# A change to a kernel

A Trainium2 kernel in raw Bass. Each change is traced through the code before it is run; then its result is given, and at the end why.

## The inputs

From the reference program:

~~~python
D_MODEL = 2048
BATCH = 1
SEQ = 256
DEPTH = 1
N_META = 16
SB_HEADS = 8
SB_HEAD_DIM = D_MODEL // 16
SB_WIDTH = SB_HEADS * SB_HEAD_DIM
POOL_WINDOWS = (2, 4, 8, 16)
POOL_GROUPS = len(POOL_WINDOWS)
POOL_WIDTH = D_MODEL // 2
POOL_GROUP_DIM = POOL_WIDTH // POOL_GROUPS
Q_BLOCK = 128
RMS_EPS = 1e-6
IN_SIZES = (SB_WIDTH, SB_WIDTH, SB_WIDTH, SB_WIDTH, POOL_WIDTH, POOL_WIDTH, D_MODEL, D_MODEL)
IN_COLS = sum(IN_SIZES)
CHUNK = 64
RET_HEADS = 8
RET_DK = D_MODEL // 16
RET_DV = D_MODEL // RET_HEADS
GDN_HEADS = 16
GDN_DK = D_MODEL // GDN_HEADS
GDN_DV = D_MODEL // GDN_HEADS
CONV_K = 4
XATTN_HEADS = 4
XATTN_DH = D_MODEL // XATTN_HEADS
MEM_TOKENS = 256
D_FF = 4 * D_MODEL
ROPE_THETA = 10000.0
NORM_EPS = 1e-6
GDN_QKV = 2 * GDN_HEADS * GDN_DK + GDN_HEADS * GDN_DV
IN_SPLITS = (RET_HEADS * RET_DK, RET_HEADS * RET_DK, RET_HEADS * RET_DV, RET_HEADS * RET_DV,
             GDN_QKV, GDN_HEADS, GDN_HEADS, GDN_HEADS * GDN_DV, D_MODEL, D_MODEL)
def setup_inputs(seed=0):
    out = dict(first_inputs(seed))
    for name, value in second_inputs(seed + 1).items():
        if name != "x":
            out[name + "_2"] = value
    return out
def setup_inputs(seed=0):
    import zlib
    import numpy as np
    out = dict(_drawn_inputs(seed))
    spreads = {}
    factors = {'norm_gain': 4.155,
     'norm_mix_g_2': 3.348,
     'ret_gn_g_2': 8.0,
     'gdn_norm_g_2': 8.0,
     'norm_x_g_2': 8.0,
     'norm_mem_g_2': 8.0,
     'norm_ffn_g_2': 13.912,
     'norm_final_g_2': 7.729}
    for name, (base, spread) in spreads.items():
        noise = np.random.default_rng([zlib.crc32(name.encode()), seed]).standard_normal(out[name].shape)
        drawn = base * np.exp(spread * noise) if base else spread * noise
        out[name] = jnp.asarray(drawn.astype(out[name].dtype))
    for name, factor in factors.items():
        out[name] = (out[name] * factor).astype(out[name].dtype)
    return out
~~~

## The kernel

This version passes the check below. Parts that the changes do not touch are left out, as marked.

~~~python
import numpy as np
import concourse.bass as bass
from concourse import mybir
ALU = mybir.AluOpType
ACT = mybir.ActivationFunctionType
F32 = mybir.dt.float32
F32R = mybir.dt.float32r
I32 = mybir.dt.int32
P = P_ = 128
D = 2048
NT = 16
T = 256
META = 16
L = T + META
UNIT = 2048
PI = float(np.pi)
def pairs():
    out = []
    def add(tag, i, src, c0, nu=2, r0=0, kt=8, nc=256):
        out.append((tag, i, src, r0, c0, nu, kt, nc))
# ... lines 21 to 24 left out
    for n, tag in enumerate("qkv"):
# ... lines 26 to 37 left out
    for h in range(4):
        add("rq", h, "w_in_2", 256 * h)
        add("rk", h, "w_in_2", 1024 + 256 * h)
        add("rv", h, "w_in_2", 2048 + 512 * h, nu=4, kt=4, nc=512)
        add("rg", h, "w_in_2", 4096 + 512 * h, nu=4, kt=4, nc=512)
        add("gta", h, "w_in_2", 14368 + 512 * h, nu=4, kt=4, nc=512)
    add("gab", 0, "w_in_2", 12288, nu=1, kt=16, nc=32)
    for h in range(8):
# ... lines 46 to 48 left out
        if h % 2 == 0:
            add("gz", h // 2, "w_in_2", 12320 + 512 * (h // 2), nu=4, kt=4, nc=512)
        else:
            add("gtb", h // 2, "w_in_2", 16416 + 512 * (h // 2), nu=4, kt=4, nc=512)
    for j in range(8):
        add("mk", j, "w_xkv_2", 256 * j)
    for j in range(4):
        add("mv", j, "w_xkv_2", 2048 + 512 * j, nu=4, kt=4, nc=512)
# ... lines 57 to 62 left out
    for b in range(8):
        for j in range(4):
            add("f1", (b, j), "w_ff1_2", 1024 * b + 256 * j)
        for j in range(4):
            add("f2", (b, j), "w_ff2_2", 512 * j, nu=2, r0=1024 * b, kt=4, nc=512)
# ... lines 68 to 78 left out
TURNS = {("u", 0), ("rq", 0), ("mk", 0), ("wo2", 0), ("xq", 0), ("xo", 0), ("f1", (0, 0))}
# ... lines 80 to 91 left out
def constants():
# ... lines 93 to 121 left out
    return c, dec.reshape(P, 8 * 384)
# ... lines 123 to 144 left out
RAW, SPL = 3, 3
COLS = [(0, 256, 0), (256, 400, 112), (400, 416, 240)]
def make_plan():
    P = Plan()
# ... lines 149 to 152 left out
    P.units, P.pairs = units, []
# ... lines 154 to 166 left out
    def lo_to(n):
        while done["lo"] < min(n, 2 * len(units)):
            j, k = divmod(done["lo"], 2)
# ... lines 170 to 183 left out
    def begin(kind, tag, ready):
        t, idx, src, r0, c0, nu, kt, nc = order[done["pair"]]
# ... lines 186 to 188 left out
        P.pairs.append({"kind": kind, "tag": tag, "idx": idx, "nu": nu, "kt": kt, "nc": nc, "bank": bank, "freed": freed, "ready": ready})
        return P.pairs[-1]
    def unit(half=False, hooks={}, lazy=False, first=None, last=None, ahead=False, late=False, handed=False):
        j = done["unit"]
        done["unit"] += 1
        lo_to(2 * (j + SPL - 1))
        hi_to(j + SPL)
# ... lines 196 to 200 left out
        if half:
            slot()
        if not handed:
            lo_to(2 * (j + SPL) - 1)
        add("mm", (j, 1))
        if first:
            first()
        if last and not late:
            last()
        if ahead:
            hi_to(j + 1 + SPL)
        slot()
        if last and late:
            old = list(tasks)
            last()
            for g in tasks[len(old):]:
                next(g)
        if not lazy:
            lo_to(2 * (j + SPL))
# ... lines 220 to 222 left out
    def pair(kind, tag, ready, evac, half=False, lazy=False, hooks={}, defer=False, ahead=False, late=False, handed=None):
        p = begin(kind, tag, ready)
        full = done["unit"] + p["nu"]
        def read():
            name, value = evac(tag, p["idx"], p["bank"], full)
            main.free(p["bank"], name, value)
        for k in range(p["nu"]):
            end = k == p["nu"] - 1
            unit(half, hooks, lazy and end, read_late if k == 0 else None, (lambda: waiting.append(read)) if end and defer else read if end else None, ahead, late, k == handed)
    def turns(kind, two, ready, half=False, hooks={}):
        ps = [(begin(kind, tag, ready), evac) for tag, evac in two]
        full = done["unit"] + 3
        def read(n):
            def f():
                p, evac = ps[n]
                name, value = evac(p["tag"], p["idx"], p["bank"], full + n)
                main.free(p["bank"], name, value)
            return f
        for k in range(4):
            unit(half, hooks, first=read_late if k == 0 else None, last=read(k - 2) if k > 1 else None)
    def evac(stage, idx, b, full, by="ev", **more):
        s = 0 if stage in ("u", "k", "v", "gab", "res", "rv", "rg", "gta", "gz", "gtb") else up("sum")
        return add(stage, idx, b=b, full=full, sum=s, ev=up(by), **more)
    def emptied(r):
        return ("sum", r["sum"]) if r["sum"] else ("ev", r["ev"])
    first, ready1 = [], [None] * NT
# ... lines 249 to 265 left out
    for pi in range(2):
        t, idx, src, _, c0, nu, kt, nc = order[pi]
        first.append(main.take()[0])
        P.pairs.append({"kind": "W", "tag": t, "idx": idx, "nu": nu, "kt": kt, "nc": nc, "bank": first[pi], "freed": None, "ready": phase1})
# ... lines 270 to 295 left out
    P.sum0 = up("nrm_vec")
# ... lines 297 to 301 left out
    add("ucopy", 0, b=first[0], full=3, c=up("ucopy"))
    main.free(first[0], "ucopy", 1)
# ... lines 304 to 307 left out
    def first_rows():
        evac("u", 0, first[0], 3, pool=up("pooled"))
    def second_read():
        name, value = emptied(evac("u", 1, first[1], 4, pool=up("pooled")))
        main.free(first[1], name, value)
# ... lines 313 to 403 left out
    P.pu_end = done["unit"]
# ... lines 405 to 428 left out
    P.layer1 = P.n["a_lo"]
    phase2 = ("a_lo", [at["a2", k // 2]["lo"] for k in range(NT)])
    late = []
    def nrm(name, k, first, twice=False):
        t, tf = tmp.take() if not first else (None, None)
        r = add("nrm", (name, k), t=t, tf=tf, x=P.xlast.get(k), sq=up("nrm_act", 2 if twice else 1), s=0 if first else up("nrm_vec"))
        if not first:
# ... lines 436 to 444 left out
    P.xlast = {}
    def ev_res(stage, names):
        def f(tag, idx, bs, full):
            j = idx[1] if isinstance(idx, tuple) else idx
            r = evac("res", (stage, idx), bs, full, j=j, before=P.xlast.get(j))
# ... lines 450 to 470 left out
    def early(stage, res, last, keys):
        def f():
            for k in keys:
                add(stage, k, used=last, res=res, hi=up("a_hi"), lo=up("a_lo"))
        return {(last, 0): f}
# ... lines 476 to 492 left out
    def second_half(stage, res, keys, then=None):
        keys, used = list(keys), done["unit"]
        def f(part):
            def g():
                for k in keys[part::2]:
                    add(stage, k, used=used, **res, hi=up("a_hi"), lo=up("a_lo"))
                if then and not part:
# ... lines 500 to 509 left out
        P.mixed = up("nrm_vec")
# ... lines 511 to 516 left out
        P.mix_ready = r["r"]
        yield
        finish("tok", "token")
        P.tok_ready = at["fin", "tok"]["r"]
# ... lines 521 to 527 left out
    P.xn = {}
# ... lines 529 to 535 left out
        for _ in range(4):
# ... lines 537 to 577 left out
    def g_ret(h):
# ... lines 579 to 587 left out
        b1, f1 = side.take()
        r = add("rav", h, b=(b0, b1), bf=(f0, f1), full=up("ret_pe"), v=up("ret_vec", 8), a=up("ret_act", 2))
# ... lines 590 to 609 left out
    for h in range(4):
        if h == 0:
            turns("T", (("rq", ev_rqk(0)), ("rk", ev_rqk(1))), phase3, half=True, hooks=hooks3)
# ... lines 613 to 624 left out
    pair("G", "gab", phase3, ev_gab, half=True)
    P.cacc, P.used = None, {}
# ... lines 627 to 661 left out
        P.cacc = ("cnv_pe", r["full"])
# ... lines 663 to 674 left out
    def g_gdn(h):
        b1, f1 = side.take()
        b2, f2 = side.take()
        r = add("g_dec", h, b1=b1, f1=f1, b2=b2, f2=f2, p1=up("gdn_pe"), p2=up("gdn_pe"), a1=up("gdn_vec"), a2=up("gdn_vec"),
# ... lines 679 to 696 left out
        for d in (2, 4, 8, 16, 32):
            b1, f1 = side.take()
            r = add("g_up", (h, d), x=x, b1=b1, f1=f1, p1=up("gdn_pe"), c=up("gdn_vec", 2), v=up("gdn_vec") if d == 4 else 0)
# ... lines 700 to 711 left out
            b2, f2 = side.take()
            r = add("g_down", (h, d), c=c, b2=b2, f2=f2, p2=up("gdn_pe"), xd=up("gdn_act", 2), n=up("gdn_vec", 2 if d < 32 else 1))
# ... lines 714 to 718 left out
        b1, f1 = side.take()
        r = add("g_up64", h, x=x, b1=b1, f1=f1, p1=up("gdn_pe"), c=up("gdn_vec"))
# ... lines 721 to 723 left out
        b2, f2 = side.take()
        r = add("g_down64", h, c=c, b2=b2, f2=f2, p2=up("gdn_pe"), x=up("gdn_vec"))
# ... lines 726 to 728 left out
        for t_ in range(2):
            b1, f1 = side.take()
            r = add("g_v", (h, t_), b=b1, bf=f1, p=up("gdn_pe"), v=up("gdn_vec"))
            side.free(b1, "gdn_vec", r["v"])
            yield
            b2, f2 = side.take()
            r = add("g_o", (h, t_), b=b2, bf=f2, p=up("gdn_pe"), y=0 if t_ else up("gdn_vec", 2), o=up("gdn_vec"))
# ... lines 736 to 748 left out
        b1, f1 = side.take()
        r = add("g_tr", h, b=b1, bf=f1, p=up("gdn_pe"), m=up("gdn_m"))
# ... lines 751 to 756 left out
    for h in range(8):
        pair("T", "dq", phase3, ev_conv(0), half=True, ahead=h > 0, late=h > 0)
        pair("T", "dk", phase3, ev_conv(1), half=True, ahead=h > 0, late=h > 0)
        pair("T", "dv", phase3, ev_conv(2), half=True, ahead=h > 0, late=h > 0, handed=0 if h else None)
        if h % 2 == 0:
            pair("N", "gz", phase3, ev_gz, half=True, ahead=h > 0)
# ... lines 763 to 777 left out
        def ev_gtb(tag, h_, bs, full):
            if h_ == 3:
                memn(range(4, 8), done["unit"])
            return ev_gtb_all(tag, h_, bs, full)
        pair("N", "gtb", phase3, ev_gtb, half=True, ahead=0 < h < 7, lazy=h == 7, hooks=first_mem if h == 7 else {})
# ... lines 783 to 791 left out
    turns("T", (("mk", ev_plain("mk")), ("mk", ev_plain("mk"))), phase4, half=True, hooks=hooks4)
    for j in range(2, 8):
        pair("T", "mk", phase4, ev_plain("mk"), half=True)
# ... lines 795 to 837 left out
    turns("T", (("xq", ev_xq), ("xq", ev_xq)), phase6, half=True, hooks=hooks6)
    for j in range(2, 8):
        pair("T", "xq", phase6, ev_xq, half=True, hooks=hooks_for(j == 7, "a6", None, range(4)))
    P.xq_end = done["unit"]
# ... lines 842 to 845 left out
    turns("T", (("xo", ev_xo), ("xo", ev_xo)), phase7, half=True)
    for j in range(2, 8):
        pair("T", "xo", phase7, ev_xo, half=True, lazy=j == 7, hooks=hooks_for(j == 7, "a7", "xo", range(8)))
    P.xo_end = done["unit"]
# ... lines 850 to 852 left out
    P.b_end = None
# ... lines 854 to 863 left out
    def ev_f2(tag, i, bs, full):
        r = add("f2", i, b=bs, full=full, ev=up("fadd", 2))
# ... lines 866 to 872 left out
    def ev_f1(tag, i, bs, full):
        t, tf = tmp.take()
        r = evac("f1", i, bs, full, t=t, tf=tf, a=up("f_act"), hi=up("b_hi"), lo=up("b_lo"), b_end=P.b_end)
# ... lines 876 to 880 left out
    for b in range(8):
        if b == 0:
            turns("T", (("f1", ev_f1), ("f1", ev_f1)), phase8, half=True, hooks=hooks8)
        for j in range(2 if b == 0 else 0, 4):
            pair("T", "f1", phase8, ev_f1)
        phase_b = ("b_lo", [at["f1", (b, k // 2)]["lo"] for k in range(8)])
        if b == 7:
            add("tables", 0)
        for j in range(4 if b < 7 else 3):
            rest = {(len(units) - 3, 0): all_weights} if (b, j) == (7, 2) else {}
            pair("N", "f2", phase_b, ev_f2, hooks=rest)
        P.b_end = done["unit"]
    last, u = begin("N", "f2", phase_b), done["unit"]
    P.split = (u, u + 1)
    done["unit"] += 2
    def last_sum(m):
        add("mm", (u, m))
        add("mm", (u + 1, m))
    def last_add(m):
        t, t2 = tmp.take(), tmp.take()
        x = add("f2m", m, b=last["bank"], x=up("fadd"))
        add("fsqm", m, t=t[0], tf=t[1], x=x["x"], s=up("fsq"))
        add("fxgm", m, t=t2[0], tf=t2[1], x=x["x"], g=up("fxg"))
        return t2[0]
    def last_factor(m):
        add("fin5", m, s=up("nrm_vec"), w=up("nrm_vec"), a=up("nrm_act", 2), r=up("nrm_vec", 3))
    def last_out(by, j, m, t=None):
        add("out", (j, m), by=by, t=t, v=up("out_" + by))
    def last_store(by, j, n, m):
        add("store", (j, n, m), by=by, v=P.n["out_" + by])
    last_sum(0)
    t0 = last_add(0)
    last_factor(0)
    last_sum(1)
    last_out("act", 0, 0)
    t1 = last_add(1)
    last_out("vec", 3, 0, t0)
    last_out("act", 1, 0)
    last_store("act", 0, 2, 0)
    last_out("vec", 2, 0)
    last_store("vec", 2, 2, 0)
    last_factor(1)
    last_out("vec", 3, 1, t1)
    last_store("vec", 3, 1, 1)
    last_out("act", 0, 1)
    last_store("act", 0, 1, 1)
    for j in (1, 2):
        last_out("vec", j, 1)
# ... lines 929 to 934 stand in the diff
    sems = {}
    def S(name):
        if name not in sems:
            sems[name] = nc.alloc_semaphore("s_" + name)
        return sems[name]
    base = (nc.sbuf_base + 63) // 64 * 64
    end = nc.sbuf_usable_end
    made = [0]
    def place(off, shape, dt=F32, name=None):
        made[0] += 1
        return nc.alloc_sbuf_tensor_at(name or f"t{made[0]}", shape, dt, offset=off)
    class Arena:
        def __init__(self, off):
            self.off = off
        def get(self, shape, dt=F32, name=None):
            n = 4
            for s in shape[1:]:
                n *= s
            o = self.off
            self.off = o + (n + 63) // 64 * 64
            assert self.off <= end, ("arena", shape, self.off - end)
# ... lines 956 to 963 stand in the diff
    AL = AA[:, :].rearrange("p (k s n) -> p k s n", s=2, n=L)
    AT = AA[:, 0:2 * NT * T].rearrange("p (k s n) -> p k s n", s=2, n=T)
    X = ar.get([P_, NT, T], F32, "X")
    con_off = ar.off
    con = ar.get([P_, NCON], F32, "con")
    vec = ar.get([P_, NVEC], F32, "vec")
    tmps, tmps_r = [], []
    for i in range(4):
        o = ar.off
        tmps.append(ar.get([P_, 512], F32, f"tmp{i}"))
        tmps_r.append(place(o, [P_, 512], F32R))
    ar.off += (A_off - ar.off) % 256
    boff = ar.off
    BB = ar.get([P_, 8, 2, T], F32R, "BB")
    q0 = ar.off
    qT = ar.get([P_, 8, T], name="qT")
    kT = ar.get([P_, 8 * L + 112], name="kT")
    v = ar.get([P_, 3, 1024], name="v")
    Macc_end = ar.off + 4 * NT * T
    Macc = ar.get([P_, NT, T], name="Macc")
    spb = [ar.get([P_, 416], name=f"sp{i}") for i in range(3)]
    ab = [ar.get([P_, 416], name=f"att{i}") for i in range(2)]
    r0 = ar.get([P_, L], name="r0")
    vst = place(Macc_end, [P_, 2 * L + 112], name="vst")
    ar = Arena(q0)
    hs = ar.get([P_, NT, L], name="hs")
    ub = [ar.get([P_, L], name=f"ub{i}") for i in range(2)]
    pa = [ar.get([P_, 2, L], name=f"pa{i}") for i in range(2)]
    pooled = ar.get([P_, 8, T], name="pooled")
    gpool = ar.get([P_, 8, T], name="gpool")
    poolw = ar.get([P_, 8, 256], name="poolw")
    ar = Arena(boff)
    acc0 = ar.get([P_, 2 * L], name="acc0")
    sq0 = [ar.get([P_, 2 * L], name=f"sq{i}") for i in range(2)]
    ar = Arena(boff)
    Macc2 = ar.get([P_, NT, T], name="Mixed")
    la = ar.get([P_, 2, 16], name="la")
# ... lines 1001 to 1028 left out
    ar = Arena(ret_at)
# ... lines 1030 to 1038 left out
    ar = Arena(mark)
# ... lines 1040 to 1042 left out
        return ar.get(list(shape), name=name)
# ... lines 1044 to 1063 left out
    gz.append(ar.get([P_, 512], name="gz_1"))
# ... lines 1065 to 1071 left out
    vpc = [place(o, [P_, 2, 256], name=f"vpc{n}") for n, o in enumerate(vpos)]
    ar = Arena(rest_at)
# ... lines 1074 to 1079 left out
    ar = Arena(set1_at)
# ... lines 1081 to 1086 left out
    ar = Arena(vpos[0])
# ... lines 1088 to 1092 left out
    double = [nc.alloc_psum_tensor(f"double{i}", [P_, 1024], F32) for i in range(2)]
    bank = {i: nc.alloc_psum_tensor(f"bank{i}", [P_, 512], F32) for i in range(2, 6)}
    def C(name):
        o, n = CON[name]
        return con[:, o:o + n]
    def V(name, i, n=1):
        o = VEC[name][0]
        return vec[:, o + i:o + i + n]
    def two(x):
        return x.rearrange("p (a b) -> p a b", a=2)
    def flat(x):
        return x.rearrange("p a b -> p (a b)")
    def f2(x):
        return x[:, :, :].rearrange("p a b -> p (a b)")
    def four(x):
        return x.rearrange("p (a t) b -> p a t b", t=2)
    def bk(b):
        return bank[b][:, :].rearrange("p (a b) -> p a b", a=4)
    def bh(b):
        return bank[b][:, 0:256].rearrange("p (a b) -> p a b", a=4)
    def bc(name):
        return C(name).unsqueeze(1).broadcast_to([P_, 4, CON[name][1]])
    def by_block(x, d):
        return x.rearrange("p (b e) -> p b e", e=d)
    def odd(x, d):
        return x.rearrange("p (b two e) -> p b two e", two=2, e=d)[:, :, 1, :]
    def odds(x, d):
        return x.rearrange("p k (b two e) -> p k b two e", two=2, e=d)[:, :, :, 1, :]
    def col(x, h):
        return x[:, :, 2 * h:2 * h + 2].rearrange("p t h -> p h t").unsqueeze(3).broadcast_to([P_, 2, 2, 128])
    def X2(j):
        return flat(X[:, 2 * j:2 * j + 2, :])
    def half_of(j, k):
        w = units[j][2] * units[j][3] // 2
        return slice(k * w, (k + 1) * w)
    def A2(t, j):
        return AT[:, 2 * j:2 * j + 2, t, :]
    def XT2(j, m):
# ... lines 1131 to 1136 stand in the diff
        return whi[j % SPL][:, o:o + UNIT]
    def lo_of(j):
        o = set_off(j)[1]
        return wlo[j % SPL][:, o:o + UNIT]
    def halves(r):
        return [double[r["b"]][:, m * 512:(m + 1) * 512] for m in range(2)]
    rx = r0[:, META:L].unsqueeze(1).broadcast_to([P_, 2, T])
    c2 = cosb[:, :].unsqueeze(1).broadcast_to([P_, 2, T])
    s2 = sinb[:, :].unsqueeze(1).broadcast_to([P_, 2, T])
    SC = float(512 ** -0.5)
    HS = [k // 2 for k in range(8)] + [4] * 4 + [5] * 4
    HS_AT = [(0, 2), (2, 4), (4, 6), (6, 8), (8, 12), (12, 16)]
    TOKEN = {"mem": (fmem, "nm"), "tok": (ftok, "n2")}
    ROW = {"n1": rs1, "n3": rs, "n4": rs}
    RET_END = P.n["ret_m"]
    gdn_end = at["g_tr", 7]["m"]
    def tensor_program(q):
        asked = {}
        def free(f):
            if f:
                q.wait_ge(S(f[0]), f[1])
        def ones_sum(r, src, n):
            q.matmul(bank[r["b"]][:, 0:n], C("ones"), src, start=True, stop=True, skip_group_check=True).then_inc(S("nrm_pe"), 1)
        def mm_group(out, lhsT, rhs, start=True, stop=True):
            return q.matmul(out, lhsT, rhs, start=start, stop=stop, skip_group_check=True)
        def transpose(out, in_, ident=None):
            return q.transpose(out, in_, C("ident") if ident is None else ident)
        def operand(pr, a):
            if pr["ready"][0] == "b_lo":
                return BB[:, a, :, :]
            if pr["kind"] == "W":
                return AL[:, a, :, :]
# ... lines 1169 to 1174 stand in the diff
            pr = P.pairs[pi]
            kind, out = pr["kind"], double[pr["bank"]]
            if k == 0 and half == 0:
                free(pr["freed"])
            if j < 2:
                q.wait_ge(S("first_lo"), 2 * j + half + 1)
            else:
                q.wait_ge(S("w_lo"), 2 * j + half + 1)
            split = j in P.split
            if split:
                q.wait_ge(S("w_lo"), 2 * j + 2)
            wh = hi_of(j)[:, 0:kt * nc_].rearrange("p (t c) -> p t c", t=kt)
            wl = lo_of(j)[:, 0:kt * nc_].rearrange("p (t c) -> p t c", t=kt)
            for i in range(kt) if split else range(half * kt // 2, (half + 1) * kt // 2):
                a = k * kt + i
                name, ready = pr["ready"]
                if j < 2 and i % 4 == 2:
                    q.wait_ge(S("w_lo"), 2 * j + half + 1)
                if asked.get(name, 0) < ready[a]:
                    asked[name] = ready[a]
                    q.wait_ge(S(name), ready[a])
                both = operand(pr, a)
                hh, hl = both[:, 0, :], both[:, 1, :]
                first, last = k == 0 and i == 0, k == pr["nu"] - 1 and i == kt - 1
                for m in (half,) if split else range(1 if kind == "G" else 2):
                    cs = slice(m * 128, (m + 1) * 128)
                    if kind == "W":
                        o = out[:, m * 512:m * 512 + L]
                        mm_group(o, wh[:, i, cs], hh, start=first, stop=False)
# ... lines 1204 to 1213 stand in the diff
                        ins = mm_group(out[0:n, m * 512:m * 512 + T], wl[:, i, c], hh, start=False, stop=last)
            if split and k:
                ins.then_inc(S("last"), 1)
            elif half == 1:
                ins.then_inc(S("w_used"), 1)
        def s_r0s(_, r):
            free(r["bf"])
            q.wait_ge(S("ld_con"), 16)
            q.wait_ge(S("nrm_vec"), P.sum0)
            ones_sum(r, acc0[:, 0:L], L)
        def s_mix(g, r):
            free(r["bf"])
            q.wait_ge(S("ld_pw"), 16)
            q.wait_ge(S("pooled"), at["u", g]["pool"])
            for m in range(2):
                for k in range(2):
                    ins = mm_group(bank[r["b"]][:, m * T:(m + 1) * T], poolw[:, 2 * g + k, m * 128:(m + 1) * 128],
                                   pooled[:, 2 * g + k, :], start=m == 0 and k == 0, stop=k == 1)
            ins.then_inc(S("mix_pe"), 1)
        def s_vtr(h, r):
            free(r["bf"])
            q.wait_ge(S("pad"), 2)
            q.wait_ge(S("ev"), at["v", h // 2]["ev"])
            for k in range(3):
                o = h % 2 * L + k * 128
                ins = transpose(bank[r["b"]][:, k * 128:(k + 1) * 128], vst[:, o:o + 128])
            ins.then_inc(S("vtr_pe"), 1)
        def s_att_z(h, r):
            free(r["bf"])
            q.wait_ge(S("pad"), 1)
            q.wait_ge(S("ev"), at["k", min(h + 1, 7) // 2]["ev"])
            for k, (lo, hi, c) in enumerate(COLS):
                ins = mm_group(bank[r["b"]][:, lo:hi], kT[:, h * L + k * 128:h * L + (k + 1) * 128], qT[:, h, c:T], start=k == 0, stop=k == 2)
            ins.then_inc(S("att_pe"), 1)
        def s_att_e(h, r):
            q.wait_ge(S("att_pool"), at["att_z", h]["spc"])
            sp = spb[h % 3]
            for k, (lo, hi, c) in enumerate(COLS):
                for k2 in range(k, 3):
                    lo2, hi2, c2_ = COLS[k2]
                    ins = mm_group(bank[r["b"]][:, lo + c2_ - c:hi], C("ntri") if k2 == k else C("nones"), sp[:, lo2:hi2],
                                   start=False, stop=k2 == 2)
            ins.then_inc(S("att_pe"), 1)
        def s_att_o(h, r):
# ... lines 1258 to 1260 left out
            for k, (lo, hi, c) in enumerate(COLS):
                ins = mm_group(bank[r["b"]][:, c:T], v[:, k, h * 128:(h + 1) * 128], ab[h % 2][:, lo:hi], start=k == 0, stop=k == 2)
            ins.then_inc(S("att_pe"), 1)
        def s_fin(name, r):
# ... lines 1265 to 1268 left out
            else:
                src = TOKEN[name][1]
                q.wait_ge(S("nrm_vec"), P.mixed if name == "tok" else at["fold", src]["s"])
                for k in range(2):
                    ins = mm_group(bank[r["b"]][:, k:k + 1], acc[src][:, k * 128:(k + 1) * 128], C("ones")[:, 0:1])
# ... lines 1274 to 1284 left out
        def s_gab2(_, r):
            free(r["bf"])
            q.wait_ge(S("gab_vec"), at["gab1", 0]["v"])
            for k in range(2):
                mm_group(bank[r["b"]][:, k * 16:(k + 1) * 16], C("upto"), la[:, k, :])
            ins = mm_group(bank[r["b"]][:, 32:48], C("beyond"), la[:, 0, :])
            ins.then_inc(S("gab_pe"), 1)
        def s_rsc(key, r):
# ... lines 1293 to 1295 left out
            mm_group(bank[r["b"]][:, 0:256], rr[1][:, e, 0:128], rr[0][:, e, :])
            mm_group(bank[r["b"]][:, 256:384], rr[1][:, e, 128:256], rr[0][:, e, 128:256]).then_inc(S("ret_pe"), 1)
        def s_rav(h, r):
# ... lines 1299 to 1303 left out
            for e in range(2):
                b, cs = bank[r["b"][e]], slice(e * 256, (e + 1) * 256)
                mm_group(b[:, 0:256], ST[:, e, 0:128], V_[:, 0, cs])
                mm_group(b[:, 256:512], ST[:, e, 128:256], V_[:, 0, cs], start=True, stop=False)
                ins = mm_group(b[:, 256:512], ST[:, e, 256:384], V_[:, 1, cs], start=False, stop=True)
# ... lines 1309 to 1317 left out
        def s_cvn(key, r):
# ... lines 1319 to 1321 left out
            mm_group(bank[r["b"]][:, :], ones_r[:, :], cacc_r[:, :], start=True, stop=False)
            q.wait_ge(S("cnv_vec"), at["cvl", key]["lo"])
            mm_group(bank[r["b"]][:, :], ones_r[:, :], tmps_r[r["t"]][:, :], start=False, stop=True).then_inc(S("cnv_pe"), 1)
# ... lines 1325 to 1327 left out
        def s_g_dec(h, r):
            hd = [2 * h, 2 * h, 2 * h + 1, 2 * h + 1]
            k_ = qkv[1]
            free(r["f1"])
            q.wait_ge(S("gab_vec"), at["gab1", 0]["v"])
            for k in range(4):
                ins = mm_group(bank[r["b1"]][:, k * 128:(k + 1) * 128], la[:, k % 2, hd[k]:hd[k] + 1].broadcast_to([P_, 128]), C("upto"))
            ins.then_inc(S("gdn_pe"), 1)
            free(r["f2"])
            got("k", h)
            for k in range(4):
                ins = mm_group(bank[r["b2"]][:, k * 128:(k + 1) * 128], k_[:, k, :], k_[:, k, :])
            ins.then_inc(S("gdn_pe"), 1)
        def s_g_mat(h, r):
            free(r["f3"])
            got("q", h)
            for k in range(4):
                ins = mm_group(bank[r["b3"]][:, k * 128:(k + 1) * 128], qkv[1][:, k, :], qkv[0][:, k, :])
            ins.then_inc(S("gdn_pe"), 1)
        def s_g_x(h, r):
            free(r["bf"])
            for n, x in ((0, qkv[1]), (1, qkv[0])):
                for g in range(2):
                    ins = mm_group(bank[r["b"]][:, (2 * n + g) * 128:(2 * n + g + 1) * 128], qkv[1][:, 2 * g, :], x[:, 2 * g + 1, :])
            ins.then_inc(S("gdn_pe"), 1)
        def s_g_up(key, r):
            h, d = key
            free(r["f1"])
            q.wait_ge(S(r["x"][0]), r["x"][1])
            for k in range(4):
                ins = mm_group(by_block(bank[r["b1"]][EARLY, k * 64:(k + 1) * 64], d), Mc[h % 2][:, k, :], odd(TT_[h % 2][:, k, :], d))
            ins.then_inc(S("gdn_pe"), 1)
        def s_g_down(key, r):
            free(r["f2"])
            q.wait_ge(S("gdn_vec"), r["c"])
            for k in range(4):
                ins = mm_group(bank[r["b2"]][EARLY, k * 64:(k + 1) * 64], Td[:, k, :], Cm[:, k, :])
# ... lines 1365 to 1371 left out
        def s_g_up64(h, r):
            s = h % 2
            free(r["f1"])
            q.wait_ge(S(r["x"][0]), r["x"][1])
            for k in range(4):
                ins = mm_group(bank[r["b1"]][EARLY, k * 64:(k + 1) * 64], Mf[s][LATE, k, EARLY], TT_[s][LATE, k, LATE])
            ins.then_inc(S("gdn_pe"), 1)
        def s_g_down64(h, r):
            free(r["f2"])
            q.wait_ge(S("gdn_vec"), r["c"])
            for k in range(4):
                ins = mm_group(bank[r["b2"]][EARLY, k * 64:(k + 1) * 64], Td[EARLY, k, :], Ce[EARLY, k, :])
            ins.then_inc(S("gdn_pe"), 1)
        def s_g_v(key, r):
# ... lines 1386 to 1389 left out
            for g in range(2):
                ins = mm_group(bank[r["b"]][:, g * 128:(g + 1) * 128], TT_[h % 2][:, 2 * g + t_, :], vb[h % 2][:, 2 * g + t_, :])
            ins.then_inc(S("gdn_pe"), 1)
        def s_g_o(key, r):
# ... lines 1394 to 1397 left out
            if not t_:
                for g in range(2):
                    mm_group(b[:, 256 + g * 128:256 + (g + 1) * 128], cross[s][:, g, :], U[:, g, :])
            for g in range(2):
                o = b[:, g * 128:(g + 1) * 128]
                if t_:
                    mm_group(o, cross[s][:, 2 + g, :], U[:, g, :], start=True, stop=False)
                ins = mm_group(o, qkt[s][:, 2 * g + t_, :], U[:, 2 * t_ + g, :], start=not t_, stop=True)
# ... lines 1406 to 1417 left out
        def s_x_s(h, r):
# ... lines 1419 to 1421 left out
            for n in range(2):
                for k in range(4):
                    ins = mm_group(bank[r["b"]][:, n * T:(n + 1) * T], qx[h % 2][:, k, n * 128:(n + 1) * 128],
# ... lines 1425 to 1433 left out
        def s_x_o(key, r):
# ... lines 1435 to 1438 left out
            for e in range(2):
                k = 2 * d + e
                for mt in range(2):
                    ins = mm_group(bank[r["b"]][:, e * T:(e + 1) * T], vpc[2 * h + k // 2][:, mt, (k % 2) * 128:(k % 2 + 1) * 128],
# ... lines 1443 to 1457 left out
        for _ in range(6):
            mm_group(bank[2][:, 0:256], tmps[0][:, 0:128], tmps[0][:, 0:256])
        for stage, key in P.steps:
            if stage == "mm":
                mm(key)
            elif stage in own:
                own[stage](key, at[stage, key])
    def scalar_program(q):
# ... lines 1466 to 1468 left out
        def s_hi(key, r):
            j, k = key
            q.wait_ge(S(f"raw{j % RAW}"), 16 * (j // RAW + (1 if j % RAW == 2 else 0)))
            if j >= SPL:
                q.wait_ge(S("w_used"), j - SPL + 1)
            c = half_of(j, k)
            q.activation(hi_of(j)[:, c], raw[j % RAW][:, c], ACT.Copy).then_inc(S("w_hi"), 1)
        def s_hi0(key, r):
            j, n = key
            q.wait_ge(S(f"first{4 * j + n}"), 16)
            c = slice(512 * n, 512 * (n + 1))
            q.activation(hi_of(j)[:, c], raw[j][:, c], ACT.Copy).then_inc(S("w_hi" if n % 2 else "first_hi"), 1)
# ... lines 1481 to 1495 left out
        def s_sq0(j, r):
# ... lines 1497 to 1499 left out
            q.activation(dst[:, :], flat(hs[:, 2 * j:2 * j + 2, :]), ACT.Square).then_inc(S("nrm_act"), 1)
# ... lines 1501 to 1507 left out
        def s_gp(j, r):
            free(r["tf"])
            q.wait_ge(S("ev"), r["ev"])
            q.activation(tmps[r["t"]][:, :], flat(gpool[:, 2 * j:2 * j + 2, :]), ACT.Sigmoid).then_inc(S("sig"), 1)
# ... lines 1512 to 1549 left out
        def s_nrm(key, r):
            name, k = key
            free(r["tf"])
            if name == "nm":
                q.wait_ge(S("ld_mem"), 16)
                src = flat(Mm[:, 2 * k:2 * k + 2, :])
            else:
                q.wait_ge(S("ev"), r["x"])
                src = X2(k)
            if r["t"] is not None:
                dst = tmps[r["t"]]
            else:
# ... lines 1562 to 1564 left out
                elif name == "n3":
# ... lines 1566 to 1568 left out
            if name == "n2":
                for m in range(2):
                    q.activation(dst[:, m * T:(m + 1) * T], src[:, m * T:(m + 1) * T], ACT.Square,
                                 scale=V("final_gain", 2 * k + m)).then_inc(S("nrm_act"), 1)
            else:
                q.activation(dst[:, :], src, ACT.Square).then_inc(S("nrm_act"), 1)
# ... lines 1575 to 1640 left out
        def s_cvs(key, r):
# ... lines 1642 to 1644 left out
            q.activation(tmps[r["t"]][:, :], f2(cacc), ACT.Sigmoid).then_inc(S("cnv_act"), 1)
        def s_cvq(key, r):
            q.wait_ge(S("cnv_vec"), r["z"])
            s = tmps[r["t"]][:, :]
            q.activation(s, f2(qkv[key[1]]), ACT.Square).then_inc(S("cnv_act"), 1)
# ... lines 1650 to 1655 left out
        def s_g_dec(h, r):
# ... lines 1657 to 1660 left out
            q.activation(f2(dE), f2(dM), ACT.Exp).then_inc(S("gdn_act"), 1)
# ... lines 1662 to 1664 left out
        def s_g_down(key, r):
            h, d = key
            q.wait_ge(S("gdn_pe"), r["p2"])
            for n, x in enumerate(HALF):
# ... lines 1669 to 1710 left out
        def s_f1(i, r):
# ... lines 1712 to 1715 left out
            if r["b_end"] is not None:
# ... lines 1717 to 1747 left out
        own = {"xt": s_xt, "tables": s_tables, "fsq": s_fsq, "fsqm": s_fsqm, "fin5": s_fin5, "out": s_out, "store": s_store, "hi": s_hi, "hi0": s_hi0, "ucopy": s_ucopy, "load_vec": s_load_vec, "a1": s_a1, "sq0": s_sq0, "r0": s_r0, "gp": s_gp, "mix": s_mix, "att_z": s_att_z, "att_e": s_att_e,
# ... lines 1749 to 1754 left out
               "a6": s_a6, "f1": s_f1}
# ... lines 1756 to 1761 left out
    def vector_program(q):
# ... lines 1763 to 1777 left out
        def summed(out, r):
            both = double[r["b"]][:, :].rearrange("p (m x t) -> p m t x", m=2, x=2)
            q.reduce_sum(out, both, mybir.AxisListType.X).then_inc(S("sum"), 1)
            q.wait_ge(S("sum"), r["sum"])
        def s_lo(key, r):
# ... lines 1783 to 1785 left out
            tt(lo_of(j)[:, c], raw[j % RAW][:, c], hi_of(j)[:, c].bitcast(F32), ALU.subtract).then_inc(S("w_lo"), 1)
        def s_lo0(key, r):
# ... lines 1788 to 1790 left out
            tt(lo_of(j)[:, c], raw[j][:, c], hi_of(j)[:, c].bitcast(F32), ALU.subtract).then_inc(S("w_lo" if n % 2 else "first_lo"), 1)
# ... lines 1792 to 1815 left out
        def s_u(g, r):
# ... lines 1817 to 1826 left out
            src, n, k, lo = [ub[0], ub[1]], 1, 0, 0
            src = [x[:, :] for x in src]
            while n < 2 << g:
                lo += n
                for m in range(2):
                    ins = tt(pa[k % 2][:, m, lo:L], src[m][:, lo:L], src[m][:, lo - n:L - n], ALU.add)
# ... lines 1833 to 1835 left out
                src = [pa[k % 2][:, m, :] for m in range(2)]
                n, k = 2 * n, k + 1
            for m in range(2):
                ins = stt(pooled[:, 2 * g + m, :], src[m][:, META:L], 1.0 / (2 << g), ub[m][:, META:L], ALU.mult, ALU.subtract)
            ins.then_inc(S("pooled"), 1)
        def s_gp(j, r):
            full(r)
            g = flat(gpool[:, 2 * j:2 * j + 2, :])
# ... lines 1844 to 1901 left out
        def s_pu(j, r):
# ... lines 1903 to 1905 left out
            m = flat(Macc[:, 2 * j:2 * j + 2, :])
            tt(m, m, tmps[r["t"]][:, :], ALU.mult).then_inc(S("ev"), 1)
        def s_ga(j, r):
# ... lines 1909 to 1917 left out
            tt(x, x, flat(qT[:, 2 * j:2 * j + 2, :]), ALU.mult).then_inc(S("ga_x"), 1)
            b_lo(j, r)
        def s_au(j, r):
# ... lines 1921 to 1927 left out
            m = flat(Macc[:, 2 * j:2 * j + 2, :])
            tt(m, m, x, ALU.add).then_inc(S("merged"), 1)
        def split_low(src):
            def f(j, r):
                q.wait_ge(S("a_hi"), r["hi"])
                tt(A2(1, j), src(j), A2(0, j).bitcast(F32), ALU.subtract).then_inc(S("a_lo"), 1)
# ... lines 1934 to 1942 left out
        def s_res(key, r):
# ... lines 1944 to 1950 left out
            elif stage == "xo":
# ... lines 1952 to 1987 left out
        def s_trig(n, r):
# ... lines 1989 to 2005 left out
            elif n == 1:
                for i, c in enumerate((C1, C2, C3)):
# ... lines 2008 to 2020 left out
        def s_gab(_, r):
# ... lines 2022 to 2024 left out
            both = double[r["b"]][0:32, 0:2 * T].rearrange("p (x t) -> p t x", x=2)
            q.reduce_sum(tmps[r["t"]][0:32, 0:T], both, mybir.AxisListType.X).then_inc(S("gab_sum"), 1)
# ... lines 2027 to 2041 left out
        def ev_rqk(n):
            def f(h, r):
# ... lines 2044 to 2046 left out
                elif h >= 2:
# ... lines 2048 to 2062 left out
        def by_token(out, r):
            for m, x in enumerate(halves(r)):
                ins = ts1(out(m), x, ftok[:, m:m + 1], ALU.mult)
            ins.then_inc(S("ev"), 1)
        def gate_on(gate, last, stage):
            def f(h, r):
                if last:
                    q.wait_ge(S("gated"), at[last, h]["g"])
# ... lines 2071 to 2155 left out
        def s_cvv(h, r):
# ... lines 2157 to 2159 left out
            tt(f2(qkv[2]), f2(cacc), tmps[r["t"]][:, :], ALU.mult).then_inc(S("cnv_vec"), 1)
        def s_cvq(key, r):
# ... lines 2162 to 2165 left out
            tt(f2(qkv[n]), f2(cacc), tmps[r["t"]][:, :], ALU.mult).then_inc(S("cnv_vec"), 1)
# ... lines 2167 to 2169 left out
        def s_cvy(key, r):
            q.wait_ge(S("cnv_act"), at["cvn", key]["a"])
            x = f2(qkv[key[1]])
# ... lines 2173 to 2178 left out
        def s_g_dec(h, r):
# ... lines 2180 to 2185 left out
            stt(f2(dM), f2(dM), -1.0, f2(dM), ALU.mult, ALU.min).then_inc(S("gdn_vec"), 1)
# ... lines 2187 to 2220 left out
        def s_g_up(key, r):
# ... lines 2222 to 2224 left out
            for n, x in enumerate(HALF):
# ... lines 2226 to 2247 left out
        def s_g_v(key, r):
# ... lines 2249 to 2252 left out
            q.tensor_copy(flat(U[:, 2 * t_:2 * t_ + 2, :]), bank[r["b"]][:, 0:256]).then_inc(S("gdn_vec"), 1)
# ... lines 2254 to 2273 left out
        def s_g_tr(h, r):
            q.wait_ge(S("gdn_pe"), r["p"])
            m = flat(Macc2[:, 2 * h:2 * h + 2, :])
# ... lines 2277 to 2320 left out
        def s_x_t(h, r):
            q.wait_ge(S("xat_pe"), r["full"])
            q.tensor_copy(f2(pT), bank[r["b"]][:, :]).then_inc(S("xat_vec"), 1)
        def s_x_o(key, r):
# ... lines 2325 to 2328 left out
            q.tensor_copy(flat(Mx[:, 4 * h + 2 * d:4 * h + 2 * d + 2, :]), bank[r["b"]][:, :]).then_inc(S("xat_vec"), 1)
# ... lines 2330 to 2337 left out
        def s_f2(i, r):
            b, j = i
            if b:
                q.wait_ge(S("fadd"), at["f2", (b - 1, j)]["ev"])
# ... lines 2342 to 2351 left out
        def s_f2m(m, r):
            q.wait_ge(S("fadd"), at["f2", (6, 3)]["ev"])
            q.wait_ge(S("last"), m + 1)
# ... lines 2355 to 2373 left out
        def s_out(key, r):
            if r["by"] == "vec":
# ... lines 2376 to 2378 left out
                src = XT2(j, m) if j < 3 else tmps[r["t"]][:, :]
                ts1(XT2(j, m), src, rs5[:, m:m + 1], ALU.mult).then_inc(S("out_vec"), 1)
        own = {"lo": s_lo, "lo0": s_lo0, "a1": s_a1, "sq0": s_sq0, "fold0": s_fold0, "r0": s_r0, "u": s_u, "gp": s_gp, "mix": s_mix, "q": s_q,
# ... lines 2382 to 2394 left out
               "x_t": s_x_t, "x_o": s_x_o, "f1": s_f1, "f2": s_f2, "fxg": s_fxg, "f2m": s_f2m, "fxgm": s_fxgm, "fin5": s_fin5, "out": s_out}
# ... lines 2396 to 2398 left out
    def gpsimd_program(q):
# ... lines 2400 to 2407 left out
        for stage, key in P.steps:
# ... lines 2409 to 2413 left out
            elif stage == "pad_v":
                q.wait_ge(S("b_lo"), at["mix", 3]["lo"])
                q.memset(vst[:, 2 * L:2 * L + 112], 0.0).then_inc(S("pad"), 1)
            elif stage == "att_z":
                q.wait_ge(S("att_sp"), r["sp"])
                causal(spb[key % 3])
            elif stage == "att_e":
                q.wait_ge(S("att_act"), r["a"])
                causal(ab[key % 2])
            elif stage == "begin2":
                q.wait_ge(S("a_lo"), P.layer1)
                q.dma_start(pi32[:, :], A["pos"]).then_inc(S("ld_pos"), 16)
                q.dma_start(f2(dec), A["dec"]).then_inc(S("ld_dec"), 16)
                q.dma_start(Mm[:, :, :], A["memT"]).then_inc(S("ld_mem"), 16)
            elif stage == "rshift":
# ... lines 2429 to 2431 left out
                x, y = f2(rqk[h % 2][n]), tmps[r["t"]]
# ... lines 2433 to 2436 left out
            elif stage == "g_nrm":
# ... lines 2438 to 2443 left out
            elif stage == "g_clear":
                q.wait_ge(S("gdn_pe"), at["g_v", (key, 1)]["p"])
                q.memset(TT_[key % 2][EARLY, :, LATE], 0.0).then_inc(S("cleared"), 1)
            elif stage == "begin_gdn":
# ... lines 2448 to 2451 left out
    def sync_program(q):
        def s_load(j, r):
# ... lines 2454 to 2456 left out
            q.dma_start(raw[j % RAW][:, 0:w], A["wall"][j, :, 0:w]).then_inc(S(f"raw{j % RAW}"), 16)
        def s_load0(key, r):
            j, n = key
            c = slice(512 * n, 512 * (n + 1))
            q.dma_start(raw[j][:, c], A["wall"][j, :, c]).then_inc(S(f"first{4 * j + n}"), 16)
# ... lines 2462 to 2469 left out
        def s_load_mb(n, r):
# ... lines 2471 to 2474 left out
            q.dma_start(mblk[n][:, :], flat(A["memT"][:, 2 * n:2 * n + 2, :])).then_inc(S(f"mb{n}"), 16)
# ... lines 2476 to 2478 left out
        def s_store(key, r):
            j, n, m = key
            if m and r["by"] == "act":
                return
            c = slice(512 * j, 512 * (j + n))
            q.wait_ge(S("out_" + r["by"]), r["v"])
            q.dma_start(A["out"][:, m, c], XT[:, m, c]).then_inc(S("stored"), 16)
        own = {"load": s_load, "load0": s_load0, "load_hs": s_load_hs, "load_con": s_load_con, "load_rest": s_load_rest, "load_mb": s_load_mb, "load_fg": s_load_fg, "store": s_store}
        for stage, key in P.steps:
            if stage in own:
                own[stage](key, at.get((stage, key)))
        q.wait_ge(S("stored"), 16 * 6)
    with nc.Block() as block:
        @block.tensor
        def _(q):
            tensor_program(q)
        @block.scalar
        def _(q):
            scalar_program(q)
        @block.vector
        def _(q):
            vector_program(q)
        @block.gpsimd
        def _(q):
            gpsimd_program(q)
        @block.sync
        def _(q):
            sync_program(q)
def feature_major(a):
    n, d = a.shape
    return np.ascontiguousarray(a.reshape(n, d // P, P).transpose(2, 1, 0))
def columns(a):
    return a.reshape(-1, P).T
def layout(inputs):
    g = {k: np.asarray(v) for k, v in inputs.items()}
    order = pairs()
    wall = np.zeros((sum(p[5] for p in order), P, UNIT), np.float32)
# ... lines 2516 to 2522 stand in the diff
        vec[:, o:o + m] = v
    for name in ("norm_gain", "final_gain", "norm_mix_g_2", "norm_x_g_2", "norm_mem_g_2", "norm_ffn_g_2", "norm_final_g_2",
                 "pool_scale", "ret_gn_g_2", "gdn_norm_g_2"):
        put(name, columns(g[name].reshape(-1)))
    put("conv_w_2", g["conv_w_2"][0].reshape(4, 48, P).transpose(2, 1, 0).reshape(P, 192))
    put("dt", np.broadcast_to(g["gdn_dt_bias_2"][0], (P, 16)))
    put("alog", np.broadcast_to(g["gdn_a_log_2"][0], (P, 16)))
    con, dec = constants()
    return {
        "wall": wall, "vec": vec, "con": con, "dec": dec,
        "xT": feature_major(g["x"][0]), "hsT": feature_major(np.concatenate([g["meta_tokens"], g["x"][0]], axis=0)), "memT": feature_major(g["mem_2"][0]),
        "fgain": np.ascontiguousarray(np.broadcast_to(g["norm_final_g_2"].reshape(-1), (P, D))),
        "poolw": np.ascontiguousarray(g["pool_w"][0].reshape(8, P, 256).transpose(1, 0, 2)),
        "pos": np.ascontiguousarray(np.broadcast_to(g["positions_2"][0].astype(np.int32), (P, T))),
    }
def kernel(**inputs):
    import concourse.bacc as bacc
    from concourse.bass_utils import run_bass_kernel_spmd as run
    nc = bacc.Bacc("TRN2", target_bir_lowering=False, num_devices=1)
    arrays = layout(inputs)
    A = {k: nc.dram_tensor(f"in_{k}", a.shape, mybir.dt.from_np(a.dtype), kind="ExternalInput").ap() for k, a in arrays.items()}
    A["out"] = nc.dram_tensor("out_0", (P, 2, D), F32, kind="ExternalOutput").ap()
    program(nc, A)
    r = run(nc, [{f"in_{k}": a for k, a in arrays.items()}], core_ids=[0])
    got = r.results[0]["out_0"]
    return np.ascontiguousarray(got.transpose(1, 0, 2).reshape(1, T, D))
~~~

## The check

Each version is built for the chip and then run in the instruction-level simulator with its race detector on. The run must end, and the outputs must be finite and agree with the reference within bounds. A version can fail by a data race, a semaphore race, a deadlock, NaN or inf, wrong values, a read of memory that it has not written, or a refusal by the build. The simulator fills memory that was never written with NaN and refuses most reads of bytes that still belong to an earlier tile.

## Change 1, to the kernel above

~~~diff
--- before.py
+++ after.py
@@ -929,6 +929,25 @@
         last_store("vec", j, 1, 1)
     assert done["unit"] == len(units) and done["pair"] == len(order) and not tasks
     return P
+NONE = (None, (0, 0))
+PLAIN = (None, None, None, (0, 16))
+FEATURE_WAYS = {
+    (0, 1): (None, (4, 8), None, (0, 16)), (0, 2): ((4, 8), None, None, (0, 16)), (0, 3): ((4, 8), (4, 8), None, (0, 16)),
+    (1, 0): ((4, 8), (4, 16), None, (0, 16)), (1, 1): ((4, 8), (2, 8), None, (0, 16)), (1, 2): ((4, 8), (8, 8), None, (0, 16)), (1, 3): ((4, 8), (4, 4), None, (0, 16)),
+    (2, 0): ((4, 8), (8, 4), None, (0, 16)), (2, 1): ((4, 8), (16, 8), None, (0, 16)), (2, 2): (None, (4, 16), None, (0, 16)), (2, 3): (None, (2, 8), None, (0, 16)),
+    (3, 0): (None, (8, 8), None, (0, 16)), (3, 1): ((16, 8), None, None, (0, 16)), (3, 2): ((2, 8), (4, 8), None, (0, 16)), (3, 3): ((4, 4), (4, 8), None, (0, 16)),
+    (4, 0): ((8, 4), (4, 8), None, (0, 16)), (4, 1): ((16, 4), (4, 8), None, (0, 16)), (4, 2): ((32, 4), (4, 8), None, (0, 16)), (4, 3): ((32, 8), (4, 8), None, (0, 16)),
+    (5, 0): ((4, 8), (4, 8), None, (0, 0)), (5, 1): ((4, 8), (4, 8), None, (0, 32)), (5, 2): ((4, 8), (4, 8), None, (0, 48)), (5, 3): ((4, 8), (4, 8), None, (16, 16)),
+    (6, 0): ((4, 8), (4, 8), None, (32, 32)), (6, 1): ((4, 8), (4, 8), None, (8, 8)), (6, 2): (None, None, None, (8, 24)), (6, 3): ((4, 8), (4, 16), None, (32, 48)),
+    (7, 0): (None, None, 2, (0, 16)), (7, 1): ((4, 8), (4, 8), 2, (0, 16)), (7, 2): ((4, 8), (4, 8), 16, (0, 16)), (7, 3): (None, None, 16, (0, 16)),
+}
+TOKEN_WAYS = {}
+for n, way in enumerate(((None, (0, 0)), ((4, 8), (0, 0)), ((4, 8), (16, 0)), ((4, 8), (32, 0)), ((4, 8), (24, 0)), ((4, 8), (0, 16)), ((4, 8), (0, 32)),
+                         ((4, 8), (0, 48)), ((4, 8), (16, 16)), ((4, 8), (32, 32)), ((4, 8), (24, 24)), ((4, 8), (8, 8)), ((4, 8), (8, 24)), ((4, 8), (4, 4)),
+                         (None, (16, 16)), (None, (32, 32)), (None, (0, 32)), (None, (8, 8)), ((4, 4), (0, 0)), ((8, 4), (0, 0)), ((16, 4), (0, 0)),
+                         ((32, 4), (0, 0)), ((64, 4), (0, 0)), ((32, 8), (0, 0)), ((2, 2), (0, 0)), ((16, 8), (16, 16)), ((2, 8), (16, 16)), ((8, 8), (16, 16)),
+                         ((4, 16), (16, 16)), ((2, 16), (8, 8)), ((4, 8), (2, 2)), ((4, 8), (0, 0)))):
+    TOKEN_WAYS[divmod(n, 4)] = way
 def program(nc, A):
     P = make_plan()
     at, units = P.at, P.units
@@ -956,8 +975,8 @@
             return place(o, shape, dt, name)
     ar = Arena(base)
     raw = [ar.get([P_, UNIT], F32, f"raw{i}") for i in range(RAW)]
-    whi = [ar.get([P_, UNIT + 0], F32R, f"whi{i}") for i in range(SPL)]
-    wlo = [ar.get([P_, UNIT + 64], F32R, f"wlo{i}") for i in range(SPL)]
+    whi = [ar.get([P_, UNIT + 32], F32R, f"whi{i}") for i in range(SPL)]
+    wlo = [ar.get([P_, UNIT + 48], F32R, f"wlo{i}") for i in range(SPL)]
     ar.off += (base - ar.off) % 256
     A_off = ar.off
     AA = ar.get([P_, 2 * NT * L], F32R, "AA")
@@ -1131,6 +1150,10 @@
         return XT[:, m, 512 * j:512 * (j + 1)]
     def set_off(j):
         pr = P.pairs[units[j][0]]
+        if pr["tag"] == "f2":
+            return TOKEN_WAYS.get(pr["idx"], NONE)[1]
+        if pr["tag"] == "f1":
+            return FEATURE_WAYS.get(pr["idx"], PLAIN)[3]
         return (0, 16 if pr["kind"] == "T" else 0)
     def hi_of(j):
         o = set_off(j)[0]
@@ -1169,6 +1192,8 @@
             if pr["tag"] in ("gp", "q", "mp", "ga", "ma"):
                 return AL[:, a, :, META:L]
             return AT[:, a, :, :]
+        def walk(way, x):
+            return x if way is None else x.rearrange("p (b s r) -> p s b r", s=way[0], r=way[1])
         def mm(key):
             j, half = key
             pi, k, kt, nc_ = units[j]
@@ -1204,10 +1229,21 @@
                         mm_group(o, wh[:, i, cs], hl, start=False, stop=False)
                         ins = mm_group(o, wl[:, i, cs], hh, start=False, stop=last)
                     elif kind == "N":
-                        o = out[:, m * 512:(m + 1) * 512]
-                        mm_group(o, hh[:, cs], wh[:, i, :], start=first, stop=False)
-                        mm_group(o, hh[:, cs], wl[:, i, :], start=False, stop=False)
-                        ins = mm_group(o, hl[:, cs], wh[:, i, :], start=False, stop=last)
+                        way = TOKEN_WAYS.get(pr["idx"], NONE)[0] if pr["tag"] == "f2" else None
+                        o, h_, l_ = walk(way, out[:, m * 512:(m + 1) * 512]), walk(way, wh[:, i, :]), walk(way, wl[:, i, :])
+                        mm_group(o, hh[:, cs], h_, start=first, stop=False)
+                        mm_group(o, hh[:, cs], l_, start=False, stop=False)
+                        ins = mm_group(o, hl[:, cs], h_, start=False, stop=last)
+                    elif pr["tag"] == "f1":
+                        long, short, rows, _ = FEATURE_WAYS.get(pr["idx"], PLAIN)
+                        o, s_ = out[:, m * 512:(m + 1) * 512], out[:, m * 512:m * 512 + T]
+                        wh_, wl_ = wh[:, i, cs], wl[:, i, cs]
+                        if rows == 2:
+                            wh_, wl_ = (x[:, i, :].rearrange("p (c m) -> p m c", m=2)[:, m, :] for x in (wh, wl))
+                        if rows == 16:
+                            wh_, wl_ = (x.rearrange("p (c n) -> p n c", n=16)[:, 2 * i + m, :] for x in (hi_of(j), lo_of(j)))
+                        mm_group(walk(long, o), wh_, walk(long, flat(both)), start=first, stop=False)
+                        ins = mm_group(walk(short, s_), wl_, walk(short, hh), start=False, stop=last)
                     else:
                         n, c = (nc_, slice(0, nc_)) if kind == "G" else (128, cs)
                         mm_group(out[0:n, m * 512:m * 512 + 2 * T], wh[:, i, c], both, start=first, stop=False)
@@ -2516,7 +2552,14 @@
     for n, (pi, k) in enumerate(unit_order(order)):
         tag, idx, src, r0, c0, nu, kt, ncol = order[pi]
         r = r0 + k * kt * P
-        wall[n, :, 0:kt * ncol] = g[src][0][r:r + kt * P, c0:c0 + ncol].reshape(kt, P, ncol).transpose(1, 0, 2).reshape(P, kt * ncol)
+        part = g[src][0][r:r + kt * P, c0:c0 + ncol]
+        rows = FEATURE_WAYS.get(idx, PLAIN)[2] if tag == "f1" else None
+        part = part.reshape(kt, P, ncol).transpose(1, 0, 2)
+        if rows == 2:
+            part = part.reshape(P, kt, 2, P).transpose(0, 1, 3, 2)
+        if rows == 16:
+            part = part.reshape(P, 16, P).transpose(0, 2, 1)
+        wall[n, :, 0:kt * ncol] = part.reshape(P, kt * ncol)
     vec = np.zeros((P, NVEC), np.float32)
     def put(name, v):
         o, m = VEC[name]
~~~

### Trace

1. The diff, in order.
 - New tables `PLAIN`, `FEATURE_WAYS` (keys of f1) and `TOKEN_WAYS` (32 entries for f2). Each holds walk patterns and a pair of offsets; the feature entries also hold `rows`.
 - `whi` goes from UNIT+0 to UNIT+32 columns, `wlo` from UNIT+64 to UNIT+48.
 - `set_off` picks the offsets per pair for f1 and f2.
 - `walk` is a new rearrange helper.
 - `mm`: kind "N" walks the PSUM output and the weights. A new f1 branch walks the output and the moving operand and may read the weights with `rows` 2 or 16.
 - `layout`: the host permutes f1 weights when `rows` is 2 or 16.
 - No semaphore, wait or increment is altered.

2. Table keys. The f1 and f2 pairs are added with idx `(b, j)`, b 0..7, j 0..3. `FEATURE_WAYS` has every key except (0,0), which falls to `PLAIN`. `TOKEN_WAYS` has 7+7+7+7+4 = 32 entries, and `divmod(n, 4)` gives (0,0)..(7,3). No default is met by accident.

3. Do the offsets stay inside the buffers? The largest hi offset is 32 and 32+2048 = 2080 is the width of `whi`. The largest lo offset is 48 and 48+2048 = 2096 is the width of `wlo`. T pairs elsewhere use lo offset 16. The smallest nonzero offset, 2, is 8 bytes, a multiple of the fp32 element, which the Trainium skill's SBUF page asks for. In bounds.

4. Space. Before: 3·8192 + 3·8192 + 3·8448 = 74496 bytes, a multiple of 256. After: 24576 + 3·8320 + 3·8384 = 74688, padded to 74752. The growth is 256 bytes per partition. The later arena sizes are partly left out, so the total cannot be formed; `A_off` keeps its alignment relative to `base`.

5. Does a new offset let unit j overwrite bytes that unit j-3 still uses in the same slot? `s_hi` waits `w_used` for `j - SPL + 1`, so all matmuls of unit j-3 are finished, at whatever offset. `s_lo` reads `hi_of(j)` of the same half; its wait lines are left out, but subtraction from hi needs that hi. All engines call the same `hi_of` and `lo_of`, so the names resolve to the same bytes.

6. Walks. For f2, x has 512 columns: (4,8) gives b=16, (64,4) gives b=2, (32,8) gives b=2, (2,2) gives b=128. All divide. For f1 long on 512: (32,8) gives b=2, (32,4) gives b=4. Short on 256: (16,8) gives b=2, (4,16) gives b=4. Output and moving operand are walked alike, so column n of the product still lands at column n. `flat(both)` merges `AT[:, a, :, :]`, contiguous over s and n, to 512 columns. Every output stays within one 512-column fp32 bank, with a partition dim and at most three free dims. `start` is set at k=0, i=0 on all 512 columns; the short add goes to columns 0..255, as the old branch did. These closings hold.

7. `rows == 2`, pair (7,0) or (7,1). The host writes per row tile i a 256-block ordered (c, m). The read `wh[:, i, :]` as "p (c m) -> p m c" takes element 2c+m of block i. Values agree. Block i lies at columns 256·i..256·i+255, so i=0..3 stays in columns 0..1023, the first half.

8. `rows == 16`, pairs (7,2) and (7,3), values. The host views (kt=8, 256) as 16 groups of 128, group n = 2i+m, and transposes to position 16·c + n. The kernel reads group 2i+m with step 16. The values agree when the whole unit is present.

9. Is the whole unit present when half 0 runs? `half_of(j, 0)` is columns 0..1023 and `half_of(j, 1)` is 1024..2047, as `w = 8*256//2 = 1024`. `mm((j, 0))` waits `q.wait_ge(S("w_lo"), 2 * j + half + 1)`, that is 2j+1, then runs i = 0..3. For i=0, m=0 the stationary columns are 0, 16, ..., 2032; c=64 reads column 1024 and c=127 reads 2032. For i=3, m=1 they are 7, 23, ..., 2039. So 64 of the 128 columns of each operand, hi and lo, belong to half 1, whose lo write brings `w_lo` to 2j+2. The extra wait `2 * j + 2` is under `if split`, and `P.split` names only the last two units, of f2 (7,3). It does not cover f1.

10. Could another wait order it? At k=0, half=0 there is `free(pr["freed"])`. With two double banks the bank was last used by pair p-2, ending at unit j-3. Its evacuation is queued in `unit(j-3)` by `last()`, after `lo_to(2*(j-3+SPL)-1)` = `lo_to(2j-1)`, whose last half is (j-1, 0). So on Vector that evacuation precedes lo (j-1, 1), and thus lo (j, 0) and lo (j, 1). Its signal proves nothing about (j, 1). The activation wait through `asked` concerns the operand of phase 8, already met in block 0. The second unit of the pair, k=1, does not even have the `freed` wait.

11. Could `w_lo` at 2j+1 imply the later half? Each `s_lo` raises it by one when its own half completes, so 2j+1 is reached with (j, 1) still to run. The plan's early placement of lo (j, 1) puts it ahead on Vector's queue, but the engines run independently and only semaphores order them, as the Trainium skill's architecture overview states. So the PE read of `wlo[j % 3]` columns beyond 1023 and the Vector write of lo (j, 1) are unordered. For the hi side the Scalar write of (j, 1) is likewise not shown to be covered by the wait.

12. What else would the missing order give? In timing, lo (j, 1) usually runs units ahead, so the values may come out right. If late, the read takes old weights of unit j-3, finite and written, so NaN is unlikely. The race detector is on, and the missing order exists on every schedule.

13. Forecast: offsets, walks and host permutation hold. The fault is the step-16 weight read of f1 (7,2) and (7,3) in half 0, reaching columns that only the unawaited second half writes. It should be reported as a data race on the split weights between TensorE and VectorE (or ScalarE). Space and operand legality are lesser doubts, without a printed line against them.

Verdict before the run: it fails with a data race (chance of passing: 7 in 100).

### Result

The version failed with a data race.

~~~text
RaceCondition: Single-core race (core 0)
READ(whi0_52) without proper synchronization with prior op WRITE(whi0_52) which is Activation instruction #1535, but this READ is only synchronized with Activation instructions through #1534.
Prior Instruction I-21324 : ACT Activation wait:S[s_w_used]>=451 out=[dt.float32r@whi0_52_set+1024:[[2080, 128], [1, 1024]]] in=[dt.float32@raw0_49_set+1024:[[2048, 128], [1, 1024]], 0, 1, 0] func=ActivationFunctionType.Copy  update:S[s_w_hi]++1
Current Instruction I-16801 :  PE Matmult wait:S[s_w_lo]>=907 out=[dt.float32@double0_set:[[1024, 128], [8, 4], [32, 16], [1, 8]]] in=[dt.float32r@AA_58_set:[[8704, 128], [8, 4], [32, 16], [1, 8]], dt.float32r@whi0_52_set:[[2080, 128], [16, 128]]] start_tensor_calc=True stop_tensor_calc=False tile_size=(128, 128) tile_position=(0, 0) 
~~~

## Trying a fix

Step 9 found it. `w_lo>=907` is 2j+1 for j = 453, first unit of f1 (7,2). The `whi0` step-16 read reaches columns 1024 up, written under ACT's `w_used>=451`. Half 0 needs the 2j+2 wait, in (7,3) too.

~~~diff
--- before.py
+++ after.py
@@ -1207,5 +1207,5 @@
                 q.wait_ge(S("w_lo"), 2 * j + half + 1)
             split = j in P.split
-            if split:
+            if split or (pr["tag"] == "f1" and FEATURE_WAYS.get(pr["idx"], PLAIN)[2] == 16):
                 q.wait_ge(S("w_lo"), 2 * j + 2)
             wh = hi_of(j)[:, 0:kt * nc_].rearrange("p (t c) -> p t c", t=kt)
~~~

The count 2j+2 brings the second half's lo write, which itself subtracts the matching hi, so both operands are whole. The plan queues that lo before unit j's evacuation, and it depends only on unit j-3 being used, so no cycle of waits should form. Counts and space stay as they are. The remaining doubt is a fault later in block 7 that this race hid. Chance of passing: 90 in 100.

The patched version passed the check.

The pass confirms that the wait for 2j+2 closes the race and that nothing later in block 7 failed; the patched version was not run on a chip. The patch cures the fault and keeps the step-16 layout, but half 0 of each unit of both pairs may no longer start before half 1 is split.

The forecast's "depends only on unit j-3 being used" is false: `s_hi` also waits `S(f"raw{j % RAW}")`, and `s_lo`'s waits are left out.

## Why change 1 failed

By the Trainium skill's architecture overview, engines run in parallel and order only through semaphores; the code adds that each half of a unit has its own count. Before the change `wh[:, i, cs]` kept row tile i in its own 256 columns, inside the half that the wait covered, so one count per half was enough. A chip could also read stale weights; not run.

The trace in hindsight. Step 9 decided it; steps 10 and 11 rightly found no other wait that closes it.

Step 12's "usually runs units ahead" is a guess at timing that no run shows. Step 5 leaned on the left-out wait lines of `s_lo`. Step 13 put VectorE first and ScalarE in brackets, where the message names Activation. The lo-side read has the same gap by the code, though the message does not name it; the one wait added covers both.

The doubts on space and operand legality are settled for the checker: the patched version keeps the buffer widths, the walks and the offsets.

To carry over. When a change alters the layout or the reads of a buffer that is filled and awaited in parts, list the lowest and highest column each read touches and compare them with the parts its waits cover.
